# A change to a kernel

A Trainium2 kernel in Tile. Each change is traced through the code before it is run; then its result is given, and at the end why.

## The inputs

From the reference program:

~~~python
D_MODEL = 1024
BATCH = 1
SEQ = 2048
DEPTH = 1
MIX_WIDTH = D_MODEL
ATT_WIDTH = MIX_WIDTH // 2
POOL_WIDTH = MIX_WIDTH - ATT_WIDTH
HEAD_DIM = 64
N_Q_HEADS = ATT_WIDTH // HEAD_DIM
N_KV_HEADS = 2
Q_PER_KV = N_Q_HEADS // N_KV_HEADS
KV_WIDTH = N_KV_HEADS * HEAD_DIM
Q_BLOCK = 128
GRID_W = 64
AXIS_ROPE_DIM = HEAD_DIM // 2
ROPE_THETA = 10000.0
POOL_WINDOWS = (2, 4, 8, 16)
N_POOL_GROUPS = len(POOL_WINDOWS)
POOL_GROUP_DIM = POOL_WIDTH // N_POOL_GROUPS
IN_PROJ_WIDTH = ATT_WIDTH + 2 * KV_WIDTH + POOL_WIDTH
D_FF = 2816
CONV_W = 3
N_MOD = 6
EPS = 1e-6
kernel_name = "hybrid_gqa_pool_convffn_adaln_block"
_drawn_inputs = setup_inputs
def setup_inputs(seed: int = 0) -> dict:
    key = jax.random.key(seed)
    ks = jax.random.split(key, 16)
    f32 = jnp.float32
    nrm = lambda k, shape, s: jax.random.normal(k, shape, f32) * s
    return {
        "x": nrm(ks[0], (BATCH, SEQ, D_MODEL), 1.0),
        "c": nrm(ks[1], (BATCH, D_MODEL), 1.0),
        "w_ada": nrm(ks[2], (DEPTH, D_MODEL, N_MOD * D_MODEL), 0.5 * D_MODEL ** -0.5),
        "b_ada": nrm(ks[3], (DEPTH, N_MOD * D_MODEL), 0.01),
        "norm1_g": 1.0 + nrm(ks[4], (DEPTH, D_MODEL), 0.02),
        "w_in": nrm(ks[5], (DEPTH, D_MODEL, IN_PROJ_WIDTH), D_MODEL ** -0.5),
        "q_norm_g": 1.0 + nrm(ks[6], (DEPTH, HEAD_DIM), 0.02),
        "k_norm_g": 1.0 + nrm(ks[7], (DEPTH, HEAD_DIM), 0.02),
        "w_pool": nrm(ks[8], (DEPTH, N_POOL_GROUPS, POOL_GROUP_DIM, POOL_GROUP_DIM), POOL_GROUP_DIM ** -0.5),
        "pool_scale": 1.0 + nrm(ks[9], (DEPTH, POOL_WIDTH), 0.1),
        "w_out": nrm(ks[10], (DEPTH, MIX_WIDTH, D_MODEL), MIX_WIDTH ** -0.5),
        "norm2_g": 1.0 + nrm(ks[11], (DEPTH, D_MODEL), 0.02),
        "w_up": nrm(ks[12], (DEPTH, D_MODEL, 2 * D_FF), D_MODEL ** -0.5),
        "conv_w": nrm(ks[13], (DEPTH, CONV_W, 2 * D_FF), CONV_W ** -0.5),
        "conv_b": nrm(ks[14], (DEPTH, 2 * D_FF), 0.01),
        "w_down": nrm(ks[15], (DEPTH, D_FF, D_MODEL), D_FF ** -0.5),
    }
def setup_inputs(seed=0):
    import zlib
    import numpy as np
    out = dict(_drawn_inputs(seed))
    spreads = {}
    factors = {'b_ada': 5.252,
     'norm1_g': 8.0,
     'q_norm_g': 8.0,
     'k_norm_g': 8.0,
     'pool_scale': 2.97,
     'norm2_g': 8.0,
     'conv_b': 34.441}
    for name, (base, spread) in spreads.items():
        noise = np.random.default_rng([zlib.crc32(name.encode()), seed]).standard_normal(out[name].shape)
        drawn = base * np.exp(spread * noise) if base else spread * noise
        out[name] = __import__('jax').numpy.asarray(drawn.astype(out[name].dtype))
    for name, factor in factors.items():
        out[name] = (out[name] * factor).astype(out[name].dtype)
    return out
~~~

## The kernel

This version passes the check below. Parts that the changes do not touch are left out, as marked.

~~~python
from contextlib import ExitStack
import numpy as np
import concourse.bass as bass
import concourse.tile as tile
from concourse import mybir
from concourse.masks import make_identity
from concourse._compat import with_exitstack
F32 = mybir.dt.float32
F32R = mybir.dt.float32r
BF16 = mybir.dt.bfloat16
AF = mybir.ActivationFunctionType
ALU = mybir.AluOpType
AX = mybir.AxisListType
PSUM = bass.MemoryType.PSUM
P = 128
T = 2048
D = 1024
KD = D // P
NH = 8
HD = 64
NKV = 2
NG = 4
D_FF = 2816
NF = D_FF // P
EPS = 1e-6
BT = 256
NB = T // BT
QC = 512
NC = T // QC
NKT = T // P
HT = 1024
SL = 342
def step(gen, n=1):
    for _ in range(n):
        try:
            next(gen)
        except StopIteration:
            return False
    return True
def drain(gen):
    for _ in gen:
        pass
@with_exitstack
def hybrid_block(ctx: ExitStack, tc: tile.TileContext, x, c, w_ada, b_ada, norm1_g, w_in,
# ... lines 45 to 47 left out
    V, S, G, PE, SP = nc.vector, nc.scalar, nc.gpsimd, nc.tensor, nc.sync
# ... lines 49 to 54 left out
    def rows(v):
        return v.rearrange("(a p) -> a p", p=P)
# ... lines 57 to 60 left out
    g_scr = tc.dram_tile([P, D], F32, name="g_scr")
    wo_scr = tc.dram_tile([2, D, D], F32, name="wo_scr")
    x1_scr = tc.dram_tile([T, D], F32, name="x1_scr")
    h2_scr = tc.dram_tile([KD, P, T], F32, name="h2_scr")
    r_scr = tc.dram_tile([NH * NC, 2, 1, QC], F32, name="r_scr")
    const = ctx.enter_context(tc.tile_pool(name="const", bufs=1))
    ident = const.tile([P, P], F32, name="ident")
    make_identity(nc, ident)
    identr = const.tile([P, P], F32R, name="identr")
    V.tensor_copy(out=identr, in_=ident)
    ones = const.tile([P, P], F32, name="ones")
    G.memset(ones, 1.0)
    onesz = const.tile([P, 192], F32, name="onesz")
    G.memset(onesz, 0.0)
    G.memset(onesz[:, 64:128], 1.0)
    onesr = const.tile([P, 192], F32R, name="onesr")
    V.tensor_copy(out=onesr, in_=onesz)
    mhalf = const.tile([P, 16], F32, name="mhalf")
    G.memset(mhalf, -0.5)
    cols = const.tile([P, 256], F32, name="cols")
    mod_c = const.tile([P, 4, KD], F32, name="mod_c")
    CC, CB, CN1, CN2, CPS, CCB, CW = 0, 8, 56, 64, 72, 76, 128
    def wcol(tap, j):
        n = tap * 44 + j
        return cols[:, CW + n:CW + n + 1] if n < 128 else cols[:, 120 + n - 128:121 + n - 128]
    def rstd_of(pool, ss, n, inv):
        r = pool.tile([P, n], F32, tag=f"rstd{n}", name="rstd", bufs=2)
        G.tensor_scalar(out=r, in0=ss, scalar1=inv, scalar2=EPS, op0=ALU.mult, op1=ALU.add)
        G.tensor_tensor(out=r, in0=r, in1=mhalf[:, 0:n], op=ALU.pow)
        return r
    with tc.tile_pool(name="p1", bufs=1) as p1, \
            tc.tile_pool(name="ps1", bufs=1, space=PSUM) as ps1:
        wi_hi, wi_lo = ([p1.tile([P, KD, n], F32R, name=f"wi_{nm}{n}") for n in (768, 512)]
                        for nm in ("hi", "lo"))
        def wcols(w, c0, n):
            return w[0][:, :, c0:c0 + n] if c0 < 768 else w[1][:, :, c0 - 768:c0 - 768 + n]
        rows_c = p1.tile([P, 2, BT], F32, tag="hf", name="rows_c", bufs=2)[0:8, 0, 0:P]
        SP.dma_start(out=rows_c, in_=rows(c[0]))
        tpc = ps1.tile([P, 512], F32, tag="tp", name="tpcc", bufs=2)
        PE.transpose(out=tpc[:, 0:8], in_=rows_c, identity=ident[0:8, 0:8])
        cact = const.tile([P, KD], F32, name="cact")
        S.activation(out=cact, in_=tpc[:, 0:8], func=AF.Silu)
        rows_a = p1.tile([P, P], F32, tag="rows", name="rows_a", bufs=2)
        G.memset(rows_a, 0.0)
        SP.dma_start(out=rows_a[8:56], in_=rows(b_ada))
        SP.dma_start(out=rows_a[56:64], in_=rows(norm1_g))
        SP.dma_start(out=rows_a[64:72], in_=rows(norm2_g))
        SP.dma_start(out=rows_a[72:76], in_=rows(pool_scale))
        SP.dma_start(out=rows_a[76:120], in_=rows(conv_b))
        cw = conv_w.rearrange("w (a p) -> (w a) p", p=P)
        SP.dma_start(out=rows_a[120:124], in_=cw[128:132])
        rows_b = p1.tile([P, P], F32, tag="rows", name="rows_b", bufs=2)
        SP.dma_start(out=rows_b, in_=cw[0:128])
        tp = ps1.tile([P, 512], F32, tag="tp", name="tpc", bufs=2)
        PE.transpose(out=tp[:, 0:128], in_=rows_a, identity=ident)
        PE.transpose(out=tp[:, 128:256], in_=rows_b, identity=ident)
        V.tensor_copy(out=cols, in_=tp[:, 0:256])
        g10 = p1.tile([P, 10, HD], F32, name="g10")
        qkrow = p1.tile([P, P], F32, tag="rows", name="qkrow", bufs=2)[0:1, :]
        SP.dma_start(out=qkrow[:, 0:64], in_=q_norm_g.unsqueeze(0))
        SP.dma_start(out=qkrow[:, 64:128], in_=k_norm_g.unsqueeze(0))
        gq = ps1.tile([P, 512], F32, tag="tp", name="gq", bufs=2)
# ... lines 123 to 125 left out
        def big(tag):
            t = p1.tile([P, KD, BT], F32R, tag=tag, name=f"big_{tag}", bufs=2).bitcast(F32)
            t = t.rearrange("p k t -> p (k t)")
            return [t[:, 0:D], t[:, D:2 * D]]
        def small(tag, shape, dtype=F32R, bufs=1):
            t = p1.tile(shape, dtype, tag=tag, name=f"small_{tag}", bufs=bufs)
            if dtype is F32R:
                t = t.bitcast(F32)
            if len(shape) == 3:
                t = t.rearrange("p a b -> p (a b)")
            elif len(shape) == 4:
                t = t.rearrange("p a b c -> p (a b c)")
            return t[:, 0:D]
        BG = V
        def gen_acc(sec, acc, stage, ahead=2, eng=V):
            was = []
            def load(k):
                if k < KD:
                    was.append(stage())
                    SP.dma_start(out=was[k], in_=w_ada[k * P:(k + 1) * P, sec * D:(sec + 1) * D])
# ... lines 146 to 157 left out
        def mod_col(sec, slot, acc):
            ps = ps1.tile([P, 512], F32, tag="pu", name=f"mc{sec}", bufs=2)
            for j in range(KD):
                PE.matmul(ps[:, j:j + 1], acc[:, j * P:(j + 1) * P], ones[:, 0:1], start=True, stop=True)
            tc.keep_in_program_order(
                V.tensor_tensor(out=mod_c[:, slot], in0=ps[:, 0:KD],
                                in1=cols[:, CB + 8 * sec:CB + 8 * sec + 8], op=ALU.add))
        def mod_scale(slot, cn):
            V.scalar_tensor_tensor(out=mod_c[:, slot], in0=mod_c[:, slot], scalar=1.0,
                                   in1=cols[:, cn:cn + 8], op0=ALU.add, op1=ALU.mult)
        def new_acc(sec):
            return p1.tile([P, D], F32, tag="macc", name=f"macc{sec}", bufs=1)
        def stage():
            return p1.tile([P, D], F32, tag="stage", name="stage", bufs=2)
        def gen_col(sec, slot, cn=None):
            acc = new_acc(sec)
            yield from gen_acc(sec, acc, stage, eng=BG)
            for _ in range(4):
                yield
            mod_col(sec, slot, acc)
            if cn is not None:
                mod_scale(slot, cn)
            yield
        def gen_row(sec, slot):
# ... lines 182 to 187 left out
            for n in range(2):
                ps = ps1.tile([P, 512], F32, tag="pu", name=f"mr{sec}_{n}", bufs=2)
# ... lines 190 to 198 left out
            for i, k in enumerate(ks):
# ... lines 200 to 206 left out
                wh = p1.tile([P, D], F32R, tag="woh", name=f"woh{k}", bufs=1)
# ... lines 208 to 213 left out
        def gen_h(b):
            xns = []
            for t in range(2):
                tok = b * BT + t * P
                xt = p1.tile([P, D], F32, tag="xt", name=f"xt{tok}", bufs=3)
                SP.dma_start(out=xt, in_=x[tok:tok + P])
                junk = p1.tile([P, D], BF16, tag="junk", name=f"junk{tok}", bufs=1)
                ss = p1.tile([P, 1], F32, tag="ss", name=f"ss{tok}", bufs=2)
# ... lines 222 to 226 left out
            h_hi = p1.tile([P, KD, BT], F32R, tag="h_hi", name=f"h_hi{b}", bufs=2)
            h_lo = p1.tile([P, KD, BT], F32R, tag="h_lo", name=f"h_lo{b}", bufs=2)
            hts[b] = (h_hi, h_lo)
            for kp in range(KD // 2):
                tp = ps1.tile([P, 2, BT], F32, tag="tp", name=f"tp{b}_{kp}", bufs=2)
                hf = p1.tile([P, 2, BT], F32, tag="hf", name=f"hf{b}_{kp}", bufs=2)
# ... lines 233 to 250 left out
        def stage_a():
            it[0] += 1
            return bufs_a[(it[0] - 1) % len(bufs_a)]
# ... lines 254 to 272 left out
        wp_hi = p1.tile([P, NG, P], F32R, name="wp_hi")
        wp_lo = p1.tile([P, NG, P], F32R, name="wp_lo")
        wps = stage()[:, 0:NG * P].rearrange("p (g d) -> p g d", g=NG)
        SP.dma_start(out=wps, in_=w_pool.rearrange("g c d -> c g d"))
        S.copy(out=wp_hi, in_=wps)
        V.tensor_tensor(out=wp_lo, in0=wps, in1=wp_hi.bitcast(F32), op=ALU.subtract)
        edge = p1.tile([P, NG, 16], F32, name="edge")
# ... lines 280 to 287 left out
        UW = BT + 24
        RB = 0
        prev_u = [None] * NG
        def gen_u(b, us):
            h_hi, h_lo = hts[b]
            last = b == NB - 1
            for g in range(NG):
                u = p1.tile([P, UW], F32, tag=f"u{g}", name=f"u{b}_{g}", bufs=2 + g // 2)
# ... lines 296 to 301 left out
                ps = ps1.tile([P, 512], F32, tag="pu", name=f"pu{b}_{g}", bufs=2)
# ... lines 303 to 312 left out
        def gen_qkv(b, t, chains):
# ... lines 314 to 316 left out
            pa = ps1.tile([P, 512], F32, tag="pq", name=f"pa{tok}", bufs=3)
            pb = ps1.tile([P, 512], F32, tag="pq", name=f"pb{tok}", bufs=3)
# ... lines 319 to 325 left out
            raw = p1.tile([P, 10, HD], F32, tag="raw", name=f"raw{tok}", bufs=2)
# ... lines 327 to 329 left out
            vst = p1.tile([P, NKV, P], F32R, tag="vst", name=f"vst{tok}", bufs=2)
# ... lines 331 to 337 left out
            cs_t = p1.tile([P, 2, HD], F32, tag="rope", name=f"rope{tok}", bufs=2)
            SP.dma_start(out=cs_t, in_=rope[tok:tok + P])
            chains.append((b, tok, raw, cs_t))
        def gen_rope(b, tok, raw, cs_t, res):
            E = V if b >= RB else G
            t1 = p1.tile([P, 10, HD], F32, tag="t1", name=f"t1{tok}", bufs=1)
# ... lines 344 to 346 left out
            ss = p1.tile([P, 10], F32, tag="ss10", name=f"ss10{tok}", bufs=2)
# ... lines 348 to 365 left out
            khl = p1.tile([P, NKV, 4, HD], F32R, tag="khl", name=f"khl{tok}", bufs=1)
# ... lines 367 to 372 left out
            qhl = p1.tile([P, NH, 2, HD], F32R, tag="qhl", name=f"qhl{tok}", bufs=1)
# ... lines 374 to 378 left out
        def gen_tr(tok, qhl, khl):
            for _ in range(4):
                yield
            tr = ps1.tile([P, 4, P], F32R, tag="tr", name=f"trk{tok}", bufs=1)
# ... lines 383 to 388 left out
            kst = p1.tile([P, 2 * NKV, P], F32, tag="kst", name=f"kst{tok}", bufs=1)
# ... lines 390 to 393 left out
            else:
                qst = p1.tile([P, NH, P], F32, tag="qst", name=f"qst{tok}", bufs=1)
            for hb in range(2):
                tr = ps1.tile([P, 4, P], F32R, tag="tr", name=f"tr{tok}_{hb}", bufs=1)
# ... lines 398 to 403 left out
        def windows(b, us):
            last = b == NB - 1
            nout = BT + (8 if last else 0)
            L = 16 + BT + (8 if last else 0)
            res = []
            for g in range(NG):
# ... lines 410 to 412 left out
                for lev in range(g + 1):
                    sh = 1 << lev
                    dst = p1.tile([P, UW], F32, tag=f"win{lev % 2}", name=f"win{b}_{g}_{lev}", bufs=1)
# ... lines 416 to 418 left out
                pf = p1.tile([P, 264], F32, tag="pf", name=f"pf{b}_{g}", bufs=1)
# ... lines 420 to 431 left out
                ph = p1.tile([P, 264], F32R, tag="ph", name=f"ph{b}_{g}", bufs=2)
                pl = p1.tile([P, 264], F32R, tag="pl", name=f"pl{b}_{g}", bufs=2)
# ... lines 434 to 438 left out
        def gen_mix(b, us):
            nout = BT + (8 if b == NB - 1 else 0)
            t0 = b * BT
            mst = [p1.tile([P, NG, 264], F32R, tag=f"mst{i}", name=f"mst{b}_{i}", bufs=1) for i in range(2)]
# ... lines 443 to 446 left out
            for g in range(NG):
# ... lines 448 to 452 left out
                ps = ps1.tile([P, 512], F32, tag="pu", name=f"pm{b}_{g}", bufs=2)
# ... lines 454 to 464 left out
        def chain(*gens):
            for g in gens:
                yield from g
        late = chain(gen_row(2, 0), gen_col(3, 2), gen_col(4, 3, CN2), gen_row(5, 1))
# ... lines 469 to 519 left out
    with tc.tile_pool(name="po", bufs=1, side="right", reuse_waits="tile") as po, \
            tc.tile_pool(name="ps2", bufs=1, space=PSUM, reuse_waits="tile") as ps2:
        ctx2 = ExitStack()
        ctx4 = ExitStack()
        pw = ctx4.enter_context(tc.tile_pool(name="pw", bufs=1, side="right", reuse_waits="tile"))
        px = ctx2.enter_context(tc.tile_pool(name="px", bufs=1, side="right", reuse_waits="tile"))
        p2 = ctx2.enter_context(tc.tile_pool(name="p2", bufs=1, reuse_waits="tile"))
        kA = p2.tile([P, NKV, T], F32R, name="kA")
        kB = p2.tile([P, NKV, T], F32R, name="kB")
        vt = p2.tile([P, NKT, 5 * HD], F32R, name="vt")
        p2.tile([P, QC], F32, tag="att", name="att_place", bufs=1)
        wo = [[pool.tile([P, 4, D], F32R, name=f"wo{half}_{i}") for i in range(2)]
              for half, pool in ((0, po), (1, pw))]
        def load_kv(a):
            for t0, t1 in ((0, T - BT), (T - BT, T)):
                for i, m in enumerate((kA, kB)):
                    G.dma_start(out=m[:, a, t0:t1], in_=k_scr[i, a, :, t0:t1])
                G.dma_start(out=vt[:, t0 // P:t1 // P, 192 * a:192 * a + P],
                            in_=v_scr[t0:t1, a].rearrange("(n p) d -> p n d", p=P))
        def load_wo(half):
            for i, m in enumerate(wo[half]):
                G.dma_start(out=m, in_=wo_scr[i, half * 4 * P:(half + 1) * 4 * P].rearrange(
                    "(k p) n -> p k n", p=P))
        V.tensor_copy(out=vt[:, :, 128:192], in_=ones[:, 0:64].unsqueeze(1).broadcast_to([P, NKT, 64]))
        units = [(c_, h) for c_ in range(NC) for h in range(NH)]
        NU = len(units)
        qtiles = {}
        def load_q(u):
            if u >= NU:
                return
            c_, h = units[u]
            qa = p2.tile([P, QC], F32R, tag="qa", name=f"qa{u}", bufs=3)
            qb = p2.tile([P, QC], F32R, tag="qb", name=f"qb{u}", bufs=3)
            cs = slice(c_ * QC, (c_ + 1) * QC)
            G.dma_start(out=qa, in_=q_scr[h, :, cs])
            G.dma_start(out=qb[0:64], in_=q_scr[h, 0:64, cs])
            qtiles[u] = (qa, qb)
        def gen_max(u):
# ... lines 558 to 560 left out
            mx = p2.tile([P, 4, 4], F32, tag="mx", name=f"mx{u}", bufs=2)
            for jq in range(16):
                for j, qt in ((jq // 4, jq % 4) if u == 0 else (jq % 4, jq // 4),):
                    ps = ps2.tile([P, 512], F32, tag="mx", name=f"pmx{u}_{qt}_{j}", bufs=2)
                    PE.matmul(ps, qa[:, qt * P:(qt + 1) * P], kA[:, a, j * 512:(j + 1) * 512],
                              start=True, stop=True)
                    V.tensor_reduce(out=mx[:, qt, j:j + 1], in_=ps, axis=AX.X, op=ALU.max)
                    yield
            nm = p2.tile([P, 4], F32R, tag="nm", name=f"nm{u}", bufs=2)
            V.tensor_reduce(out=nm, in_=mx, axis=AX.X, op=ALU.max, negate=True)
            row = ps2.tile([P, 512], F32, tag="mx", name=f"row{u}", bufs=2)
            yield
            for qt in range(4):
                PE.matmul(row[0:1, qt * P:(qt + 1) * P], nm[:, qt:qt + 1], identr, start=True, stop=True)
            S.copy(out=qb[64:65, :], in_=row[0:1, :])
            yield
        att = {}
        open_units = {}
        ONE_PE = 2
        E1, E2 = V, G
        def gen_unit(u):
            c_, h = units[u]
            a = h // 4
            qa, qb = qtiles.pop(u)
            acc = p2.tile([P, QC], F32, tag="acc", name=f"acc{u}", bufs=1)
            A = ps2.tile([P, 512], F32, tag="A", name=f"A{u}", bufs=1)
            B = ps2.tile([P, 512], F32, tag="B", name=f"B{u}", bufs=1)
            o64 = slice(64 * a, 64 * a + P)
            pend = []
            first = []
            def pv(kt, ph, pl):
                PE.matmul(A, vt[:, kt, 192 * a:192 * a + P], ph, start=kt == 0, stop=kt == NKT - 1)
                PE.matmul(B, vt[:, kt, 64 + 64 * a:192 + 64 * a], pl, start=kt == 0, stop=False)
                if kt >= NKT - ONE_PE:
                    PE.matmul(B, onesr[:, o64], ph, start=False, stop=False)
            for kt in range(NKT):
                ks = slice(kt * P, (kt + 1) * P)
                s = ps2.tile([P, 512], F32, tag="S", name=f"S{u}_{kt}", bufs=3)
                PE.matmul(s, kA[:, a, ks], qa, start=True, stop=False)
                PE.matmul(s, kB[0:65, a, ks], qb[0:65], start=False, stop=True)
                ph = p2.tile([P, QC], F32R, tag="ph", name=f"ph{u}_{kt}", bufs=4)
                pl = p2.tile([P, QC], F32R, tag="pl", name=f"pl{u}_{kt}", bufs=3)
                S.activation(out=ph, in_=s, func=AF.Exp, scale=0.125)
                S.activation(out=s, in_=s, func=AF.Exp, scale=0.125)
                V.tensor_tensor(out=pl, in0=s, in1=ph.bitcast(F32), op=ALU.subtract)
                if kt == 1:
                    G.tensor_tensor(out=acc, in0=first[0].bitcast(F32), in1=ph.bitcast(F32), op=ALU.add)
                elif 1 < kt < NKT - ONE_PE:
                    G.tensor_tensor(out=acc, in0=acc, in1=ph.bitcast(F32), op=ALU.add)
                first.append(ph)
                pend.append((kt, ph, pl))
                if len(pend) > 2:
                    pv(*pend.pop(0))
                yield
            while pend:
                pv(*pend.pop(0))
                yield
            PE.matmul(B, onesz[:, o64], acc, start=False, stop=True)
            dr = slice(64 * a, 64 * a + 64)
            rr = slice(64 - 64 * a, 128 - 64 * a)
            r0 = 64 - 64 * a
            o1 = p2.tile([P, QC], F32, tag="o1", name=f"o1{u}", bufs=1)
            rb = p2.tile([P, QC], F32, tag="rb", name=f"rb{u}", bufs=1)
            rc = p2.tile([P, 4], F32, tag="rc", name=f"rc{u}", bufs=2)
            S.copy(out=o1[dr], in_=A[rr])
            S.copy(out=o1[r0:r0 + 1], in_=B[r0:r0 + 1])
            V.tensor_tensor(out=o1[dr], in0=A[dr], in1=o1[dr], op=ALU.add)
            V.tensor_tensor(out=o1[dr], in0=B[dr], in1=o1[dr], op=ALU.add)
            if u == NU - 1:
                V.reciprocal(out=o1[r0:r0 + 1], in_=o1[r0:r0 + 1])
                open_units[u] = (o1, o1[r0:r0 + 1], dr)
                yield
                return
            SP.dma_start(out=r_scr[u, 0], in_=o1[r0:r0 + 1])
            SP.dma_start(out=rc, in_=r_scr[u, 0].rearrange("o (p i) -> (o p) i", i=4))
# ... lines 636 to 640 left out
        def finish(u):
            c_, h = units[u]
            o1, rb, dr = open_units.pop(u)
            if u == NU - 1:
                row, rb = rb, ps2.tile([P, 512], F32, tag="A", name="rb_last", bufs=1)
                PE.matmul(rb, ones[64 - dr.start:65 - dr.start, :], row, start=True, stop=True)
            if h == 0:
                pool = po if c_ % 2 else px
                att[c_] = pool.tile([P, 4, QC], F32R, tag="atth", name=f"atth{c_}", bufs=1), \
                    pool.tile([P, 4, QC], F32R, tag="attl", name=f"attl{c_}", bufs=1)
            if h % 2 == 0:
                att["f"] = p2.tile([P, QC], F32, tag="att", name=f"att{u}", bufs=1)
# ... lines 653 to 655 left out
            E = V if u == NU - 1 else E1
            E.tensor_tensor(out=at[lo:lo + 64], in0=o1[dr], in1=rb[dr], op=ALU.mult)
            if h % 2 == 1:
                S.copy(out=ah[:, h // 2], in_=at)
                E = V if u == NU - 1 else E2
                E.tensor_tensor(out=al[:, h // 2], in0=at, in1=ah[:, h // 2].bitcast(F32),
                                op=ALU.subtract)
        def load_mix(c_):
            cs = slice(c_ * QC, (c_ + 1) * QC)
            src = []
            for i in range(2):
                m = pw.tile([P, NG, QC], F32R, tag=f"mix{i}", name=f"mix{i}_{c_}", bufs=1)
                G.dma_start(out=m, in_=mix_scr[i, :, :, cs].rearrange("g p t -> p g t"))
                src.append(m)
            return src
        def gen_half(ps, src, half, t, n, start, stop):
            (sh, sl), (wh, wl) = src, wo[half]
            ts_, ns = slice(t * P, (t + 1) * P), slice(n * 512, (n + 1) * 512)
            i = 0
            for k in range(4):
                for l_, r_ in ((sh, wh), (sh, wl), (sl, wh)):
                    PE.matmul(ps, l_[:, k, ts_], r_[:, k, ns], start=start and i == 0, stop=stop and i == 11)
                    i += 1
                    yield
        def gen_out(c_, half, wait=0):
# ... lines 681 to 684 left out
            if half == 0:
                src = att.pop(c_)
            for t in range(4):
                tok = c_ * QC + t * P
                for n in range(2):
                    ns = slice(n * 512, (n + 1) * 512)
                    x1 = px.tile([P, 512], F32, tag="x1", name=f"x1{tok}_{n}_{half}", bufs=2)
                    SP.dma_start(out=x1, in_=x[tok:tok + P, ns] if half == 1 else x1_scr[tok:tok + P, ns])
                    ps = ps2.tile([P, 512], F32, tag="misc", name=f"po{tok}_{n}_{half}", bufs=1)
                    yield from gen_half(ps, src, half, t, n, True, True)
                    V.tensor_tensor(out=x1, in0=ps, in1=x1, op=ALU.add)
                    SP.dma_start(out=x1_scr[tok:tok + P, ns], in_=x1)
        def gen_ln2(t, x1, junk, hts, bank, stat, wait):
            tok = t * P
            ss = stat.tile([P, 1], F32, tag="ss2", name=f"ss2{tok}", bufs=2)
            S.activation(out=junk(), in_=x1, func=AF.Square, accum_out=ss)
            r = rstd_of(stat, ss, 1, 1.0 / D)
            for _ in range(wait[0]):
                yield
            V.tensor_scalar(out=x1, in0=x1, scalar1=r, scalar2=None, op0=ALU.mult)
            for _ in range(wait[1]):
                yield
            for q in range(2):
                tp = bank(f"tp2{tok}_{q}")
                for i in range(4):
                    k = q * 4 + i
                    PE.transpose(out=tp[:, i * P:(i + 1) * P], in_=x1[:, k * P:(k + 1) * P], identity=ident)
                    yield
                hv = hts(q)
# ... lines 714 to 717 left out
        def ln2_early(t):
            xt = pw.tile([P, NG, QC], F32R, tag="mix0", name=f"lx{t}", bufs=1)
            ht = pw.tile([P, NG, QC], F32R, tag="mix1", name=f"lh{t}", bufs=1)
            xt = xt.bitcast(F32).rearrange("p g t -> p (g t)")
            ht = ht.bitcast(F32).rearrange("p g t -> p (g t)")
            SP.dma_start(out=xt[:, 0:D], in_=x1_scr[t * P:(t + 1) * P])
            yield from gen_ln2(t, xt[:, 0:D], lambda: xt[:, D:2 * D], lambda q: ht[:, q * 512:(q + 1) * 512],
                               lambda nm: ps2.tile([P, 512], F32, tag="misc", name=nm, bufs=1), p2, LW)
        LW = (4, 4)
        tails = []
        def gen_tail_pool(tags, mix):
            for tag, bufs in tags:
                t, n = divmod(len(tails), 2)
                ps = ps2.tile([P, 512], F32, tag=tag, name=f"pt{t}_{n}", bufs=bufs)
                tails.append(ps)
                yield from gen_half(ps, mix, 1, t, n, True, False)
        mix3 = []
        def gen_first():
            mix3.extend(load_mix(NC - 1))
            for _ in range(12):
                yield
            yield from gen_tail_pool((("misc", 1), ("mx", 2), ("mx", 2)), mix3)
# ... lines 740 to 752 left out
        FU = 1
        rate = 0.0
        for u in range(NU):
            nxt = gen_max(u + 1) if u + 1 < NU else iter(())
            if u % NH == 0 and u or u == FU:
                drain(filler)
                c_ = u // NH
# ... lines 760 to 762 left out
            for _ in gen_unit(u):
                n += 1
                step(nxt)
                frac += rate
                while frac >= 1:
                    step(filler)
                    frac -= 1
                if n == 10 and u > 0:
                    finish(u - 1)
                if n == 2:
# ... lines 773 to 787 left out
        pa = ctx3.enter_context(tc.tile_pool(name="pa", bufs=1, reuse_waits="tile"))
        PARTS = ((0, 640, 322), (640, 768, 386), (1408, 640, 322))
        OPS = ("b11", "t2", "b21", "t3", "t1", "t4", "b22")
        def raw4(name):
            return pa.tile([P, D], F32, tag="raw4", name=name, bufs=4)
        def raw2(name):
            return pa.tile([P, 512], F32, tag="raw2", name=name, bufs=3)
        def gen_ops(p, res):
            o0, no, N = PARTS[p]
            pin = tc.keep_in_program_order if p else (lambda i: i)
            t = {}
            for nm in OPS:
                t[nm] = tuple(pa.tile([P, 4, 386], F32R, tag=f"{nm}{i}", name=f"{nm}{i}_{p}", bufs=1)
# ... lines 801 to 805 left out
            for k in range(4):
                hb = []
                for kh in range(2):
                    kk = 4 * kh + k
                    r = raw4(f"hb{p}_{k}_{kh}")[:, 0:2 * N]
                    SP.dma_start(out=r[:, c0:c1], in_=h2_scr[kk, :, lo:hi])
                    S.activation(out=r[:, c0:c1], in_=r[:, c0:c1], func=AF.Identity,
# ... lines 813 to 815 left out
                    if c1 < 2 * N:
                        G.memset(r[:, c1:2 * N], 0.0)
                    hb.append(r)
                    yield
                b11, b12, b21, b22 = hb[0][:, 0:N], hb[0][:, N:2 * N], hb[1][:, 0:N], hb[1][:, N:2 * N]
                def split(nm, src):
                    h_, l_ = t[nm][0][:, k, 0:N], t[nm][1][:, k, 0:N]
                    if p == 0 and nm in ("t1", "t3"):
                        V.tensor_copy(out=h_, in_=src)
                    else:
                        pin(S.copy(out=h_, in_=src))
                    pin(V.tensor_tensor(out=l_, in0=src, in1=h_.bitcast(F32), op=ALU.subtract))
                t1 = raw2(f"t1_{p}_{k}")[:, 0:N]
                G.tensor_tensor(out=t1, in0=b12, in1=b11, op=ALU.subtract)
                t2 = raw2(f"t2_{p}_{k}")[:, 0:N]
                G.tensor_tensor(out=t2, in0=b22, in1=t1, op=ALU.subtract)
                t3 = raw2(f"t3_{p}_{k}")[:, 0:N]
                G.tensor_tensor(out=t3, in0=b22, in1=b12, op=ALU.subtract)
                split("b11", b11)
                split("b21", b21)
                yield
# ... lines 837 to 846 left out
        def gen_w(p, j, res):
            raw = []
            for gv in range(2):
                st = raw4(f"wr{p}_{j}_{gv}").rearrange("p (k f) -> p k f", k=KD)
                f0 = gv * D_FF + j * P
                SP.dma_start(out=st, in_=w_up[:, f0:f0 + P].rearrange("(k p) f -> p k f", p=P))
                raw.append(st.rearrange("p k f -> p (k f)"))
            yield
            g, v = raw
            a11, a12, a21, a22 = g[:, 0:512], g[:, 512:1024], v[:, 0:512], v[:, 512:1024]
            w = {}
            E = V if (p, j) == (0, 0) else G
            def split(nm, src):
                h_ = pv.tile([P, 4, P], F32R, tag="whi", name=f"wh_{nm}{p}_{j}", bufs=7)
                l_ = pv.tile([P, 4, P], F32R, tag="wlo", name=f"wl_{nm}{p}_{j}", bufs=7)
                hf, lf = h_.rearrange("p k f -> p (k f)"), l_.rearrange("p k f -> p (k f)")
                S.copy(out=hf, in_=src)
                eng = V if E is V or PARTS[p][1] < 768 and nm in ("s3", "s4") else G
                eng.tensor_tensor(out=lf, in0=src, in1=hf.bitcast(F32), op=ALU.subtract)
                w[nm] = (h_, l_)
            split("a11", a11)
            yield
            s1, s2 = raw2(f"s1_{p}_{j}"), raw2(f"s2_{p}_{j}")
            E.tensor_tensor(out=s1, in0=a21, in1=a22, op=ALU.add)
            E.tensor_tensor(out=s2, in0=s1, in1=a11, op=ALU.subtract)
            split("s2", s2)
# ... lines 873 to 887 left out
        TW = ((1, 4), (1, 2), (1, 2), (1, 2))
        def gen_tail_att():
            src = att.pop(NC - 1)
            for t in range(4):
                tok = (NC - 1) * QC + t * P
                x1 = pv.tile([P, D], F32, tag=f"y{t}", name=f"x1{tok}", bufs=1)
                SP.dma_start(out=x1, in_=x[tok:tok + P])
                for n in range(2):
                    ns = slice(n * 512, (n + 1) * 512)
                    ps = tails[2 * t + n]
                    yield from gen_half(ps, src, 0, t, n, False, True)
                    V.tensor_tensor(out=x1[:, ns], in0=ps, in1=x1[:, ns], op=ALU.add)
                SP.dma_start(out=x1_scr[tok:tok + P], in_=x1)
                aux.append(gen_ln2(tok // P, x1, lambda: raw2("junk").bitcast(BF16),
                                   lambda q: raw2("ht"), lambda nm: bank(nm), pa, TW[t]))
                step(aux[-1])
        def bank(nm):
            if ps3:
                return ps3[0].tile([P, 512], F32, tag="py", name=nm, bufs=3)
            return ps2.tile([P, 512], F32, tag="S", name=nm, bufs=3)
        ops, wres = {}, {}
        aux, ps3 = [], []
        prep = gen_ops(0, ops)
        while step(rest):
            step(prep)
        drain(rest)
        ctx4.close()
        pv = ctx3.enter_context(tc.tile_pool(name="pv", bufs=1, reuse_waits="tile"))
        wg = gen_w(0, 0, wres)
        n = 0
        for _ in gen_tail_att():
            n += 1
            if n % 4 == 0 and not step(prep):
                step(wg)
        drain(prep)
        drain(wg)
    with tc.tile_pool(name="p3", bufs=1, reuse_waits="tile") as p3, \
            tc.tile_pool(name="ps3", bufs=1, space=PSUM, reuse_waits="tile") as ps3_:
        ps3.append(ps3_)
        def gen_wd(p, j, n, tag=""):
            src = p3.tile([P, 512], F32, tag="wds", name=f"wds{p}_{j}_{n}", bufs=2)
            SP.dma_start(out=src, in_=w_down[j * P:(j + 1) * P, n * 512:(n + 1) * 512])
            yield
            shape = [P, 4, P] if tag else [P, 512]
            pool = pv if tag else p3
            h_ = pool.tile(shape, F32R, tag=tag + "hi" if tag else "wdh", name=f"wdh{p}_{j}_{n}", bufs=7 if tag else 3)
            l_ = pool.tile(shape, F32R, tag=tag + "lo" if tag else "wdl", name=f"wdl{p}_{j}_{n}", bufs=7 if tag else 3)
            if tag:
                h_, l_ = (m.rearrange("p a b -> p (a b)") for m in (h_, l_))
            S.copy(out=h_, in_=src)
            eng = V if PARTS[p][1] < 768 else G
            eng.tensor_tensor(out=l_, in0=src, in1=h_.bitcast(F32), op=ALU.subtract)
            wds[(p, j, n)] = (h_, l_)
            yield
        G1, O0, O1, O2 = 2, 0, 1, 2
        PROD = (("1", "a11", "b11"), ("6", "s2", "t2"), ("2", "a12", "b21"), ("7", "s3", "t3"),
                ("5", "s1", "t1"), ("4", "a22", "t4"), ("3", "s4", "b22"))
        def gen_up(p, j, kmajor, res):
            o0, no, N = PARTS[p]
            w = wres.pop((p, j))
            o = ops[p]
            ug = p3.tile([P, 772], F32, tag="ug", name=f"ug{p}_{j}", bufs=1)
            uv = p3.tile([P, 772], F32, tag="uv", name=f"uv{p}_{j}", bufs=1)
            p1s = p3.tile([P, 386], F32, tag="p1s", name=f"p1s{p}_{j}", bufs=1)[:, 0:N]
            w1 = p3.tile([P, 386], F32, tag="w1", name=f"w1{p}_{j}", bufs=1)[:, 0:N]
            w7 = p3.tile([P, 386], F32, tag="w7", name=f"w7{p}_{j}", bufs=1)[:, 0:N]
            res.append((p, j, ug, uv))
            def bank(i):
                py = kmajor and i < 2
                return ps3_.tile([P, 512], F32, tag="py" if py else "pp", name=f"pp{PROD[i][0]}{p}_{j}",
                                bufs=3 if py else 5)[:, 0:N]
            def prod(ps, i, k):
                (ah, al), (bh, bl) = w[PROD[i][1]], o[PROD[i][2]]
                for m, (l_, r_) in enumerate(((ah, bh), (ah, bl), (al, bh))):
                    mm = PE.matmul(ps, l_[:, k], r_[:, k, 0:N], start=k == 0 and m == 0, stop=k == 3 and m == 2)
                    if kmajor:
                        tc.keep_in_program_order(mm)
                    yield
            def add(i, ps):
                if i == 0:
                    S.copy(out=p1s, in_=ps)
                elif i == 1:
                    V.tensor_tensor(out=w1, in0=ps, in1=p1s, op=ALU.add)
                elif i == 2:
                    V.tensor_tensor(out=ug[:, 0:N], in0=ps, in1=p1s, op=ALU.add)
                elif i == 3:
                    V.tensor_tensor(out=w7, in0=ps, in1=w1, op=ALU.add)
                elif i == 4:
                    V.tensor_tensor(out=uv[:, N:2 * N], in0=ps, in1=w7, op=ALU.add)
                    V.tensor_tensor(out=w1, in0=ps, in1=w1, op=ALU.add)
                elif i == 5:
                    V.tensor_tensor(out=uv[:, 0:N], in0=w7, in1=ps, op=ALU.subtract)
                else:
                    V.tensor_tensor(out=ug[:, N:2 * N], in0=ps, in1=w1, op=ALU.add)
            if kmajor:
                banks = [bank(i) for i in range(7)]
# ... lines 984 to 986 left out
                for i in range(7):
                    add(i, banks[i])
            else:
                for i in range(7):
                    ps = bank(i)
                    for k in range(4):
                        yield from prod(ps, i, k)
                    add(i, ps)
        def gen_gate(p, j, ug, uv):
            o0, no, N = PARTS[p]
            ac = []
            for gv, u in ((0, ug), (1, uv)):
                fj = gv * NF + j
                t_ = p3.tile([P, 768], F32, tag=f"ac{gv}", name=f"ac{gv}{p}_{j}", bufs=1)[:, 0:no]
                S.activation(out=t_, in_=u[:, 1:1 + no], func=AF.Identity,
                             scale=wcol(1, fj), bias=cols[:, CCB + fj:CCB + fj + 1])
                yield
                V.scalar_tensor_tensor(out=t_, in0=u[:, 0:no], scalar=wcol(0, fj), in1=t_,
                                       op0=ALU.mult, op1=ALU.add)
                yield
                V.scalar_tensor_tensor(out=t_, in0=u[:, 2:2 + no], scalar=wcol(2, fj), in1=t_,
                                       op0=ALU.mult, op1=ALU.add)
                if gv == 0:
                    S.activation(out=t_, in_=t_, func=AF.Silu)
                yield
                ac.append(t_)
            ag, av = ac
            V.tensor_tensor(out=ag, in0=ag, in1=av, op=ALU.mult)
            gh = p3.tile([P, 768], F32R, tag="gh", name=f"gh{p}_{j}", bufs=2)[:, 0:no]
            gl = p3.tile([P, 768], F32R, tag="gl", name=f"gl{p}_{j}", bufs=2)[:, 0:no]
            S.copy(out=gh, in_=ag)
            yield
            V.tensor_tensor(out=gl, in0=ag, in1=gh.bitcast(F32), op=ALU.subtract)
            gres[(p, j)] = (gh, gl)
            yield
        def down(p, js, n, t):
            ns = slice(n * 512, (n + 1) * 512)
            ts_ = slice(t * P, (t + 1) * P)
            ps = ps3_.tile([P, 512], F32, tag="py", name=f"py{p}_{js[0]}_{t}_{n}", bufs=3)
            i = 0
            for j in js:
                (gh, gl), (dh, dl) = gres[(p, j)], wds[(p, j, n)]
                for l_, r_ in ((gh, dh), (gh, dl), (gl, dh)):
                    PE.matmul(ps, l_[:, ts_], r_, start=i == 0, stop=i == 3 * len(js) - 1)
                    i += 1
            if js[0] == 0:
                S.copy(out=ys[t][:, ns], in_=ps)
            else:
                V.tensor_tensor(out=ys[t][:, ns], in0=ps, in1=ys[t][:, ns], op=ALU.add)
        def gen_down(p, js, n):
            for t in range(PARTS[p][1] // P):
                down(p, js, n, t)
                yield
        def gen_finish(p, n):
            ns = slice(n * 512, (n + 1) * 512)
            gb = p3.tile([P, 512], F32, tag="wds", name=f"gb{p}_{n}", bufs=2)
            SP.dma_start(out=gb, in_=g_scr[:, ns])
            for t in range(PARTS[p][1] // P):
                tok = PARTS[p][0] + t * P
                xr = raw2(f"xr{p}_{n}_{t}")
                SP.dma_start(out=xr, in_=x1_scr[tok:tok + P, ns])
                yt = ys[t][:, ns]
                V.tensor_tensor(out=yt, in0=yt, in1=gb, op=ALU.mult)
                V.tensor_tensor(out=yt, in0=yt, in1=xr, op=ALU.add)
                SP.dma_start(out=out[tok:tok + P, ns], in_=yt)
                yield
        def chain2(*gens):
            for g in gens:
                yield from g
        gres, wds = {}, {}
        seq = [(p, j) for p in range(len(PARTS)) for j in range(NF)]
        L = NF - 1
        gate = iter(())
        held = iter(())
        fin = iter(())
        for idx, (p, j) in enumerate(seq):
            nt = PARTS[p][1] // P
            nxt = gen_w(*seq[idx + 1], wres) if idx + 1 < len(seq) else iter(())
            late = (lambda p=p, j=j: chain2(gen_down(p, (j - 2,), 0), gen_down(p, (j - 2,), 1)))
            dn = late() if 2 <= j < L else iter(())
            if j == 2:
                drain(fin)
                while aux:
                    drain(aux.pop(0))
                ys = [(pv if t < 5 else p3).tile([P, D], F32, tag=f"y{t}", name=f"y{p}_{t}", bufs=1)
                      for t in range(nt)]
            wdg = chain2(*(gen_wd(p, j - 1, n) for n in range(1 if j == L else 2))) if j >= 1 else iter(())
            res = []
            n = 0
            done = 0
            for _ in gen_up(p, j, j == 0 and p > 0, res):
                n += 1
                if n % 11 == 3:
                    step(nxt)
                if n % 8 == 4:
                    step(gate)
                if n in (8, 20, 50, 60):
                    step(wdg)
                if (n - 4) * 2 * nt >= done * 78:
                    step(dn)
                    done += 1
                if n % 14 == 9:
                    step(fin)
                if aux and n % 4 == 1 and not step(aux[0]):
                    aux.pop(0)
            drain(dn)
            drain(gate)
            drain(nxt)
            drain(wdg)
            drain(held)
            held = iter(())
            if p > 0 and j == 0:
                fin = chain2(fin, gen_finish(p - 1, 1))
            gate = gen_gate(*res[0])
            if j < L:
                continue
            if p + 1 < len(PARTS):
                opg = gen_ops(p + 1, ops)
                for n in range(2):
                    dn = gen_down(p, (L - 2,), n)
                    while step(dn):
                        step(gate, G1)
                        step(opg, O1 if n else O0)
                    drain(gen_wd(p, L if n == 0 else L - 1, n))
                drain(gate)
                dn = gen_down(p, (L - 1, L), 0)
                while step(dn):
                    step(opg, O2)
                drain(gen_wd(p, L, 1))
                drain(opg)
                held = gen_down(p, (L - 1, L), 1)
                fin = gen_finish(p, 0)
            else:
                wdg = chain2(gen_wd(p, L, 0, "w"), gen_wd(p, L - 1, 1, "w"), gen_wd(p, L, 1, "w"))
                dn = late()
                while step(dn):
                    step(gate)
                    step(wdg)
                drain(gate)
                drain(wdg)
                gb = raw4("gb_last")
                SP.dma_start(out=gb, in_=g_scr)
                for t in range(nt):
                    tok = PARTS[p][0] + t * P
                    xr = raw4(f"xr_last{t}")
                    SP.dma_start(out=xr, in_=x1_scr[tok:tok + P])
                    for n in range(2):
                        ns = slice(n * 512, (n + 1) * 512)
                        down(p, (L - 1, L), n, t)
                        yt = ys[t][:, ns]
                        V.tensor_tensor(out=yt, in0=yt, in1=gb[:, ns], op=ALU.mult)
                        V.tensor_tensor(out=yt, in0=yt, in1=xr[:, ns], op=ALU.add)
                        SP.dma_start(out=out[tok:tok + P, ns], in_=yt)
_INS = ["x", "c", "w_ada", "b_ada", "norm1_g", "w_in", "q_norm_g", "k_norm_g", "w_pool", "pool_scale",
        "w_out", "norm2_g", "w_up", "conv_w", "conv_b", "w_down"]
def _rope_table():
    f32 = np.float32
    row = np.repeat(np.arange(T // 64), 64).astype(f32)
    col = np.tile(np.arange(64), T // 64).astype(f32)
    inv = (f32(1.0) / np.power(f32(10000.0), np.arange(0, 32, 2, dtype=f32) / f32(32))).astype(f32)
    tab = np.zeros((T, 2, HD), f32)
    for ax, pos in enumerate((row, col)):
        ang = (pos[:, None] * inv[None, :]).astype(f32)
        cs, sn = np.cos(ang).astype(f32), np.sin(ang).astype(f32)
        o = 32 * ax
        tab[:, 0, o:o + 16] = cs
        tab[:, 0, o + 16:o + 32] = cs
        tab[:, 1, o:o + 16] = -sn
        tab[:, 1, o + 16:o + 32] = sn
    return tab
def kernel(**inputs):
    import concourse.bacc as bacc
# ... lines 1159 to 1161 left out
    for name in _INS:
        a = np.ascontiguousarray(inputs[name])
        arrays[f"in_{name}_dram"] = a
        args.append(nc.dram_tensor(f"in_{name}_dram", a.shape, mybir.dt.from_np(a.dtype),
# ... lines 1166 to 1168 left out
    args.append(nc.dram_tensor("in_rope_dram", tab.shape, F32, kind="ExternalInput").ap())
    args.append(nc.dram_tensor("out_0_dram", (1, T, D), F32, kind="ExternalOutput").ap())
    with tile.TileContext(nc) as tc:
        hybrid_block(tc, *args)
    r = run_bass_kernel_spmd(nc, [arrays], core_ids=[0])
    return r.results[0]["out_0_dram"]
~~~

## The check

Each version is built for the chip and then run in the instruction-level simulator with its race detector on. The run must end, and the outputs must be finite and agree with the reference within bounds. A version can fail by a data race, a semaphore race, a deadlock, NaN or inf, wrong values, a read of memory that it has not written, or a refusal by the build. The simulator fills memory that was never written with NaN and refuses most reads of bytes that still belong to an earlier tile. Tile gives a tile its slot at its first write; tiles of one tag take their slots in the order in which the code first writes them, while other ready work may be reordered; a deadlock over slots is found when the kernel is built.

## Change 1, to the kernel above

~~~diff
--- before.py
+++ after.py
@@ -1050,6 +1050,25 @@
                 V.tensor_tensor(out=yt, in0=yt, in1=xr, op=ALU.add)
                 SP.dma_start(out=out[tok:tok + P, ns], in_=yt)
                 yield
+        gb_last = []
+        def gen_last(p):
+            gb = raw4("gb_last")
+            gb_last.append(gb)
+            SP.dma_start(out=gb, in_=g_scr)
+            todo = []
+            nt = PARTS[p][1] // P
+            for t in range(nt + 1):
+                if t < nt:
+                    tok = PARTS[p][0] + t * P
+                    xr = raw4(f"xr_last{t}")
+                    SP.dma_start(out=xr, in_=x1_scr[tok:tok + P])
+                    G.tensor_tensor(out=ys[t], in0=ys[t], in1=gb, op=ALU.mult)
+                    todo.append((ys[t], xr))
+                if t > 0:
+                    yt, xr = todo.pop(0)
+                    V.tensor_tensor(out=yt, in0=yt, in1=xr, op=ALU.add)
+                yield
+                yield
         def chain2(*gens):
             for g in gens:
                 yield from g
@@ -1071,6 +1090,10 @@
                 ys = [(pv if t < 5 else p3).tile([P, D], F32, tag=f"y{t}", name=f"y{p}_{t}", bufs=1)
                       for t in range(nt)]
             wdg = chain2(*(gen_wd(p, j - 1, n) for n in range(1 if j == L else 2))) if j >= 1 else iter(())
+            end = idx + 1 == len(seq)
+            if end:
+                wdg = chain2(wdg, gen_wd(p, L - 1, 1, "w"), gen_wd(p, L, 0, "w"), gen_wd(p, L, 1, "w"))
+                dn = gen_last(p)
             res = []
             n = 0
             done = 0
@@ -1080,7 +1103,7 @@
                     step(nxt)
                 if n % 8 == 4:
                     step(gate)
-                if n in (8, 20, 50, 60):
+                if n in (8, 20, 50, 60) or end and n % 8 == 0:
                     step(wdg)
                 if (n - 4) * 2 * nt >= done * 78:
                     step(dn)
@@ -1117,26 +1140,34 @@
                 held = gen_down(p, (L - 1, L), 1)
                 fin = gen_finish(p, 0)
             else:
-                wdg = chain2(gen_wd(p, L, 0, "w"), gen_wd(p, L - 1, 1, "w"), gen_wd(p, L, 1, "w"))
-                dn = late()
-                while step(dn):
-                    step(gate)
-                    step(wdg)
                 drain(gate)
-                drain(wdg)
-                gb = raw4("gb_last")
-                SP.dma_start(out=gb, in_=g_scr)
-                for t in range(nt):
+                halves = [(t, n) for t in range(nt) for n in range(2)]
+                ps_of = {}
+                def part(i, js):
+                    t, n = halves[i]
+                    if i not in ps_of:
+                        tag, bufs = ("pp", 5) if i in (3, 4, 5, 6, 7) else ("py", 3)
+                        ps_of[i] = ps3_.tile([P, 512], F32, tag=tag, name=f"pl{t}_{n}", bufs=bufs)
+                    ps = ps_of[i]
+                    for j_ in js:
+                        (gh, gl), (dh, dl) = gres[(p, j_)], wds[(p, j_, n)]
+                        for m, (l_, r_) in enumerate(((gh, dh), (gh, dl), (gl, dh))):
+                            PE.matmul(ps, l_[:, t * P:(t + 1) * P], r_, start=j_ == L - 2 and m == 0,
+                                      stop=j_ == L and m == 2)
+                    if js[-1] < L:
+                        return
+                    ns = slice(n * 512, (n + 1) * 512)
                     tok = PARTS[p][0] + t * P
-                    xr = raw4(f"xr_last{t}")
-                    SP.dma_start(out=xr, in_=x1_scr[tok:tok + P])
-                    for n in range(2):
-                        ns = slice(n * 512, (n + 1) * 512)
-                        down(p, (L - 1, L), n, t)
-                        yt = ys[t][:, ns]
-                        V.tensor_tensor(out=yt, in0=yt, in1=gb[:, ns], op=ALU.mult)
-                        V.tensor_tensor(out=yt, in0=yt, in1=xr[:, ns], op=ALU.add)
-                        SP.dma_start(out=out[tok:tok + P, ns], in_=yt)
+                    yt = ys[t][:, ns]
+                    yg = p3.tile([P, 512], F32, tag="wds", name=f"yg{t}_{n}", bufs=2)
+                    V.tensor_tensor(out=yg, in0=ps, in1=gb_last[0][:, ns], op=ALU.mult)
+                    V.tensor_tensor(out=yt, in0=yg, in1=yt, op=ALU.add)
+                    SP.dma_start(out=out[tok:tok + P, ns], in_=yt)
+                for i in range(5):
+                    part(i, (L - 2, L - 1))
+                for i in range(5):
+                    part(i, (L,))
+                    part(5 + i, (L - 2, L - 1, L))
 _INS = ["x", "c", "w_ada", "b_ada", "norm1_g", "w_in", "q_norm_g", "k_norm_g", "w_pool", "pool_scale",
         "w_out", "norm2_g", "w_up", "conv_w", "conv_b", "w_down"]
 def _rope_table():
~~~

### Trace

1. The diff, hunk by hunk.
   - Hunk 1 adds `gb_last` and `gen_last(p)`: tag `raw4` (bufs 4) for `gb_last` and `xr_last0..4`, a GpSimd multiply and a VectorE add into `ys[t]`.
   - Hunk 2, when `end` is true (last `idx`), extends `wdg` by three `gen_wd(..., "w")` (tags `whi`/`wlo`, bufs 7, source tag `wds`) and sets `dn = gen_last(p)`.
   - Hunk 3 steps `wdg` more often when `end`.
   - Hunk 4 removes the closing `late()` pass, the old loads and the `down(p, (L - 1, L), n, t)` loop. It adds `part(i, js)` over ten halves, with PSUM tags `pp` (bufs 5) and `py` (bufs 3), and `yg` in tag `wds` (bufs 2).

2. Which contributions does each half receive? For the last part, p = 2, `PARTS[2]` is (1408, 640, 322), so nt = 5, and L = 21. In the loop, `late()` runs for 2 <= j < 21 and adds j - 2, so j = 20 adds 18. Before the change, 19 came from the closing `late()` and 20, 21 from `down`. Now `part` sums 19, 20, 21 in PSUM, nine matmuls per half. `gen_last` forms ys*gb + xr, and `yg` adds ps*gb. The algebra is (ys+ps)*gb + xr, as before. No contribution is lost or doubled.

3. Does `gen_last` touch `ys` too early? It is stepped inside `gen_up(2, 21)`. The adds of j = 18 were traced and drained by `drain(dn)` in iteration 20, so each GpSimd multiply on `ys[t]` has a tracked dependence on VectorE's earlier write. Its operands are F32 in SBUF, [128, 1024], legal for GpSimd, which may not touch PSUM. `gb_last` is written by the DMA from `g_scr` before the first multiply. The step test `(n - 4) * 10 >= done * 78` admits roughly ten or eleven trips in 84, and `drain(dn)` finishes the rest of the twelve. Closed by that drain and the tracked reads and writes.

4. Tag `raw4`, 4 slots: the raw weights of (2, 21), `wr2_21_0` and `wr2_21_1`, were fetched in iteration 20 and their split work does not depend on the new tiles. Then come gb, xr0, xr1 and so on. gb stays for the end, and each xr is read by one add. Three slots rotate for five xr tiles, and every xr is freed by an add that depends on nothing later. It closes.

5. Down weights: `wdh` has 3 slots. Live at the end are 19_0, 19_1 (made in iteration 20) and 20_0 (iteration 21, `range(1)` since j == L). The tiles 20_1, 21_0, 21_1 go into `whi`/`wlo`. Those slots hold (2, 21)'s seven weights until their products finish, and the products do not wait for the new tiles. All of 19, 20, 21 for n = 0, 1 exist in `wds` after `drain(wdg)`. This closes too.

6. PSUM tags in the closing section. `halves` has ten entries. `tag, bufs = ("pp", 5) if i in (3, 4, 5, 6, 7) else ("py", 3)` gives pp to 3, 4, 5, 6, 7 (five slots) and py to 0, 1, 2, 8, 9 (three slots). The order of first writes is 0, 1, 2, 3, 4 by the first loop, then in the second loop part(0,(21)), part(5), part(1,(21)), part(6), and so on to part(3,(21)), part(8), part(4,(21)), part(9). On py the first writes are 0, 1, 2, 8, 9. So 8 takes its slot only when half 0, 1 or 2 has been given up, that is, after that half's j = 21 matmuls and the VectorE multiply that reads `ps`. Earlier users of both tags (products, `down` of 18) end on their own.

7. Gate results: what do halves 0 to 2 need for j = 21? They read `gres[(2, 21)]`, written by `drain(gate)` at the head of the new section through
   `gh = p3.tile([P, 768], F32R, tag="gh", name=f"gh{p}_{j}", bufs=2)[:, 0:no]` and the same for `gl`. The diff leaves bufs at 2. Live at that point are gh2_19 and gh2_20, one per slot. gh2_20 is written by the gate run in iteration 21. So `S.copy(out=gh, in_=ag)` for gh2_21 needs gh2_19's slot (gh2_20 is later in use).

8. When is gh2_19 given up? A tile's release depends on all its accessors. The readers of gh2_19 in the closing section are the j = 19 matmuls of every half: parts 0 to 4 in the first loop, and parts 5 to 9 in the second, through `part(5 + i, (L - 2, L - 1, L))`. The suspicion is whether all ten can run before gh2_21 exists.
   - Parts 0, 1, 2: py free, weights ready, j = 19 and 20 run.
   - Parts 3, 4: pp, run likewise.
   - Parts 5, 6, 7: pp slots three to five, so their j = 19 and 20 matmuls can run if moved ahead of the j = 21 matmuls in front of them.
   - Parts 8, 9: py, whose three slots are all held by halves 0, 1, 2.

9. Following part 8: its first write, the j = 19 matmul with `start=j_ == L - 2 and m == 0`, needs a py slot. That needs half 0, 1 or 2 finished, hence its `part(i, (L,))` matmuls, hence gh2_21. gh2_21's copy needs gh2_19's slot, hence part 8's j = 19 matmuls. That is a closed ring: gh2_19 -> part 8 -> py slot -> half 0's j = 21 -> gh2_21 -> gh2_19. Giving gh2_21 the slot of gh2_20 instead does not break it, since part 8 also reads gh2_20 for j = 20.

10. Was there such a ring before the change? There `gate` for 21 was stepped between the `late()` steps, and gh2_21's write was traced while later `down(2, (19,))` calls were still to come. Each of those calls closes its own PSUM group and is emptied by a VectorE add, so py turned over without gh2_21, and gh2_19 became free. The removed block kept no py bank open across j = 21, and the new one keeps three. Reordering ready work cannot help, because part 8's first matmul is never ready.

11. Remaining places. `yg` in `wds` rotates two slots after the weight sources are read. Its operand `ps` is the single PSUM input of the VectorE multiply, which the Trainium skill allows (at most one tensor input from PSUM). Each group's `start` falls on the first matmul of its own bank, and no two open groups share a bank, so clearing bits per bank (the skill's PSUM page) hurts nothing. `gen_up` is partly left out, but its printed `else` branch covers j = 21.

12. Weighing: steps 2 to 5 and 11 close by printed lines. Step 9 is a ring over slots that exists whatever order the scheduler picks, because it consists only of slot counts (py 3, gh 2) and data needs. It should be met while the kernel is built, before any value is computed. The forecast is a deadlock over the gate-result and `py` slots.

Verdict before the run: it deadlocks (chance of passing: 3 in 100).

### Result

The version deadlocked.

~~~text
DeadlockException: Deadlock detected!
Tile gh2_21_28818 (needed by I-28820, InstTensorCopy from kernel.py::1017) is waiting for a slot of tag 'gh' of pool 'p3' (bufs=2); all of that tag's slots are held by gh2_19_28570, gh2_20_28761.
Tile pl4_0_28927 (needed by I-28928, InstMatmult from kernel.py::1155) is waiting for a slot of tag 'py' of pool 'ps3' (bufs=3); all of that tag's slots are held by pl0_0_28822, pl0_1_28829, pl1_0_28836.
If the tiles on a line above must be live at the same time, raise bufs= for their tag or give some of them another tag.
  line 1202, in kernel: with tile.TileContext(nc) as tc:
~~~

## Trying a fix

Step 9 found this ring: `gh2_21` waits for `gh2_19` or `gh2_20`, and `pl4_0`, half 8, waits for `pl0_0`, `pl0_1`, `pl1_0`. Closing the j = 19 sums of halves 8 and 9 into `ys` before `gen_last` frees `gh2_19` without new slots.

~~~diff
--- before.py
+++ after.py
@@ -1094,4 +1094,6 @@
             if end:
                 wdg = chain2(wdg, gen_wd(p, L - 1, 1, "w"), gen_wd(p, L, 0, "w"), gen_wd(p, L, 1, "w"))
+                for n in range(2):
+                    down(p, (L - 2,), n, nt - 1)
                 dn = gen_last(p)
             res = []
@@ -1153,5 +1155,6 @@
                         (gh, gl), (dh, dl) = gres[(p, j_)], wds[(p, j_, n)]
                         for m, (l_, r_) in enumerate(((gh, dh), (gh, dl), (gl, dh))):
-                            PE.matmul(ps, l_[:, t * P:(t + 1) * P], r_, start=j_ == L - 2 and m == 0,
+                            PE.matmul(ps, l_[:, t * P:(t + 1) * P], r_,
+                                      start=j_ == (L - 2 if i < 8 else L - 1) and m == 0,
                                       stop=j_ == L and m == 2)
                     if js[-1] < L:
@@ -1168,5 +1171,5 @@
                 for i in range(5):
                     part(i, (L,))
-                    part(5 + i, (L - 2, L - 1, L))
+                    part(5 + i, (L - 2, L - 1, L) if i < 3 else (L - 1, L))
 _INS = ["x", "c", "w_ada", "b_ada", "norm1_g", "w_in", "q_norm_g", "k_norm_g", "w_pool", "pool_scale",
         "w_out", "norm2_g", "w_up", "conv_w", "conv_b", "w_down"]
~~~

The j = 19 readers left in the closing section are halves 0 to 7, which fit three `py` and five `pp` banks at once, so `gh2_19` and `gl2_19` come free. Gate result and weights of 19 are complete after iteration 20, and `ys[4]` is updated before its scaling. No space is added. The new start flag opens halves 8 and 9 at j = 20. A fault hidden behind the deadlock remains the main risk. Chance of passing: 92 in 100.

The patched version passed the check.

The run confirms that the ring was the fault, and no second one shows in the check; the patched version was not run on a chip. The patch cures the fault. It gives up the single PSUM group of halves 8 and 9: j = 19 is again a separate `down` group with a VectorE add, which the scaling of `ys[4]` must await. A third slot for `gh` and `gl` would be another place, space permitting.

## Why change 1 failed

The rule comes from the code's slot counts and the build's message: a tile's slot is released after all its accessors, so the build deadlocks when all the slots of a tag are held by tiles that each have a reader waiting for a PSUM tag whose slots are all held by open groups, and each of these groups needs the tile that is waiting for a slot of the first tag. Before the change, every j = 19 `down` call ended its own group, and banks open across j = 21 came later.

On a chip. The build stops while the instructions are being ordered, so no program exists and nothing reaches a chip.

The trace in hindsight. The forecast of a deadlock was right. Steps 7 to 9 decided it, and the message shows both ends of step 9's ring.

Recounted: ten halves, five on `pp` and five on `py`, nine matmuls per half, `py` in the order 0, 1, 2, 8, 9. Each agrees with the code of the failing version. In the patched version halves 8 and 9 take six matmuls in the closing section and three earlier in `down`.

One sentence of step 10 is false: "The removed block kept no py bank open across j = 21". Its `down(p, (L - 1, L), n, t)` calls each held a `py` bank from the j = 20 matmuls to the j = 21 ones. The step's conclusion stands, because those banks are first written after every j = 19 `down` call, so no reader of gh2_19 waits behind them.

Steps 4 and 5 rested partly on left-out lines of `gen_w`, so step 12 says too much in stating that they close by printed lines. The message does not name the tags `raw4` or `wds`. The patched version leaves the lines of both tags as they were and passed, so no slot fault shows there.

To carry over. When a change keeps PSUM groups open across a later input, list for each slot-limited tag which tiles stay live until that input exists, and check that the input's own slot does not wait on a reader that needs one of those PSUM slots.
